# A change to a kernel

A Trainium2 kernel in raw Bass. Each change is traced through the code before it is run; then its result is given, and at the end why.

## The inputs

From the reference program:

~~~python
D_MODEL = 1024
BATCH = 1
SEQ = 512
DEPTH = 1
HEAD_DIM = 64
N_HEADS = 8
N_KV_HEADS = 2
GROUP = N_HEADS // N_KV_HEADS
WINDOW = 128
BLOCK = 128
ATTN_SCALE = HEAD_DIM ** -0.5
ATTN_WIDTH = N_HEADS * HEAD_DIM
KV_WIDTH = N_KV_HEADS * HEAD_DIM
CONV_GROUPS = 8
CONV_WIDTH = CONV_GROUPS * 64
CONV_K = 3
IN_WIDTH = ATTN_WIDTH + 2 * KV_WIDTH + 3 * CONV_WIDTH + 2 * D_MODEL
D_FF = 2816
FFN_CONV_K = 3
NORM_EPS = 1e-5
DEPTH_2 = 2
CHUNK = 64
MIX_WIDTH = D_MODEL
ATT_HEADS = 8
ATT_HEAD_DIM = 64
ATT_WIDTH = ATT_HEADS * ATT_HEAD_DIM
LEFT_CHUNKS = 8
BAND = (LEFT_CHUNKS + 1) * CHUNK
REL_CLIP = 256
RET_HEADS = 4
RET_HEAD_DIM = 128
RET_WIDTH = RET_HEADS * RET_HEAD_DIM
SPLIT_WIDTHS = (ATT_WIDTH, ATT_WIDTH, ATT_WIDTH, ATT_WIDTH,
                RET_WIDTH, RET_WIDTH, RET_WIDTH, RET_WIDTH)
IN_WIDTH_2 = sum(SPLIT_WIDTHS)
EPS = 1e-6
ROPE_BASE = 10000.0
NEG_INF = -1e30
_drawn_inputs = setup_inputs
def setup_inputs(seed=0):
    out = dict(first_inputs(seed))
    for name, value in second_inputs(seed + 1).items():
        if name != "x":
            out[name + "_2"] = value
    return out
def setup_inputs(seed=0):
    import zlib
    import numpy as np
    out = dict(_drawn_inputs(seed))
    spreads = {}
    factors = {'sinks': 7.599, 'ffn_norm': 2.922, 'rel_bias_2': 8.0, 'final_gain_2': 2.867}
    for name, (base, spread) in spreads.items():
        noise = np.random.default_rng([zlib.crc32(name.encode()), seed]).standard_normal(out[name].shape)
        drawn = base * np.exp(spread * noise) if base else spread * noise
        out[name] = __import__('jax').numpy.asarray(drawn.astype(out[name].dtype))
    for name, factor in factors.items():
        out[name] = (out[name] * factor).astype(out[name].dtype)
    return out
~~~

## The kernel

This version passes the check below. Parts that the changes do not touch are left out, as marked.

~~~python
from contextlib import ExitStack
import numpy as np
import concourse.bass as bass
from concourse import mybir
F32 = mybir.dt.float32
F32R = mybir.dt.float32r
I32 = mybir.dt.int32
ALU = mybir.AluOpType
ACT = mybir.ActivationFunctionType
P = 128
SEQ = 512
NB = SEQ // P
D = 1024
KT = D // P
# ... lines 15 to 19 left out
EPS1, EPS2 = 1e-5, 1e-6
RET_HEADS, RET_DIM = 4, 128
FF_PASSES = FT // 2
IN1, BRANCH, OUT1, UP, DOWN = 0, 34, 42, 50, 94
IN2, OUT2, LAYER_UNITS = 116, 148, 40
# ... lines 25 to 31 stand in the diff
ATT1 = 20
C_MIX, C_BIN, C_FFN, C_FIN, C_GAIN, C_FGAIN, C_CONV = 0, 8, 42, 50, 58, 74, 82
N_COLS = 94
THREE_FIRST, THREE_UNITS = 8, 15
def main_bank(u):
    layer_unit = (u - IN2) % LAYER_UNITS
    if u >= IN2 and THREE_FIRST <= layer_unit < THREE_FIRST + THREE_UNITS:
# ... lines 39 to 42 left out
def emptied(u):
    return u + 1 if u < DOWN else u - IN2 + DOWN + 8 + 1
# ... lines 45 to 57 left out
def two_pi_parts(scale):
    rest, parts = 2 * np.pi * scale, []
# ... lines 60 to 69 left out
):
# ... lines 71 to 81 left out
    ident = keep("ident", [P, P], F32)
# ... lines 83 to 86 left out
    raw = keep("raw", [P, 2, 8, 256], F32)
    w_hi = keep("w_hi", [P, 4, 8, P], F32R)
    w_lo = keep("w_lo", [P, 4, 8, P], F32R)
    h = keep("h", [P, KT, SEQ], F32)
    x_hi = keep("x_hi", [P, KT, SEQ], F32R)
    x_lo = keep("x_lo", [P, KT, SEQ], F32R)
# ... lines 93 to 110 left out
    r_tok = keep("r_tok", [P, 2, NB], F32)
    unused = keep("unused", [P, 1], F32)
    region = (placed[0] + K - 1) // K * K
    def at(name, shape, dt, kb):
        size = int(np.prod(shape[1:])) * 4
        end = region + int(kb * K) + size
        assert end <= 229344, (name, end - 229344)
        return nc.alloc_sbuf_tensor_at(name, shape, dt, offset=region + int(kb * K))
# ... lines 119 to 133 left out
    q1 = at("q1", [P, 4, SEQ], F32, 64)
# ... lines 135 to 137 left out
    v_raw = at("v_raw", [P, SEQ], F32, 82)
# ... lines 139 to 143 left out
    g_hi = at("g_hi", [P, FT, SEQ], F32R, 0)
    g_lo = at("g_lo", [P, FT, SEQ], F32R, 44)
    up_in = at("up_in", [P, 2, SEQ + 2], F32, 88)
    gate_y = at("gate_y", [P, 2, SEQ], F32, 92.0625)
# ... lines 148 to 154 stand in the diff
    rv = at("rv", [P, NB, SEQ], F32, 44)
    rel = at("rel", [P, 8, SEQ], F32, 52)
    decay = at("decay", [P, RET_HEADS, SEQ], F32, 68)
    cos_t = at("cos_t", [P, SEQ], F32, 92)
# ... lines 159 to 162 left out
    swapped = at("swapped", [P, SEQ], F32, 78)
# ... lines 164 to 173 left out
    main = [nc.alloc_psum_tensor(f"main{i}", [P, SEQ], F32) for i in range(4)]
    aux = [nc.alloc_psum_tensor(f"aux{i}", [P, SEQ], F32) for i in range(4)]
# ... lines 176 to 183 left out
    def sem(name):
        return nc.alloc_semaphore(name)
# ... lines 186 to 188 left out
    raw_loaded = [sem("raw_loaded0"), sem("raw_loaded1")]
# ... lines 190 to 194 left out
    hi_ready = sem("hi_ready")
    lo_ready = sem("lo_ready")
    unit_done = sem("unit_done")
    bank_empty = sem("bank_empty")
# ... lines 199 to 205 left out
    x_ready = sem("x_ready")
# ... lines 207 to 210 left out
    norm_inverted = sem("norm_inverted")
    root_ready = sem("root_ready")
    diagonal_ready = sem("diagonal_ready")
    factor_spread = sem("factor_spread")
    factor_ready = sem("factor_ready")
    decay_loaded = sem("decay_loaded")
# ... lines 217 to 222 stand in the diff
    conv_ready = sem("conv_ready")
    scored = sem("scored")
    peaked = sem("peaked")
    peak_ready = sem("peak_ready")
# ... lines 227 to 231 left out
    mixed_read = sem("mixed_read")
# ... lines 233 to 246 left out
    rotated = sem("rotated")
# ... lines 248 to 250 left out
    ret_read = sem("ret_read")
# ... lines 252 to 286 left out
    def snapped(engine, values):
        return [v if isinstance(v, int) else engine.snap(v) for v in values]
    def pass_taps(j, i):
        return taps[:].rearrange("p (j g i c) -> p j g i c", j=3, g=2, c=2)[:, j, :, bass.ds(i, 1), :]\
# ... lines 291 to 296 stand in the diff
        return i // NB, i % NB
    block_cm = nc.Block()
    block = block_cm.__enter__()
    @block.sync
    def _(sp):
        def panel(n, first, second):
            if n >= 2:
                sp.wait_ge(lo_ready, 2 * n - 2)
            load(n % 2, first, second)
        def load(slot, first, second):
            sp.dma_start(raw[:, slot, 0:4, :], first).then_inc(raw_loaded[slot], 16)
            sp.dma_start(raw[:, slot, 4:8, :], second).then_inc(raw_loaded[slot], 16)
        def projection(n, w, c0):
            panel(n, tile_rows(w, 0, 4, c0, 256), tile_rows(w, 4, 4, c0, 256))
        def x_chunk(c):
            sp.dma_start(x_rows[:, :, 256 * c:256 * c + 256],
                         x[0, :, 256 * c:256 * c + 256].rearrange("(b p) d -> p b d", p=P))\
                .then_inc(x_loaded[c], 16)
        def small_loads():
            rows = lambda v: v.rearrange("(t p) -> t p", p=P)
            sp.dma_start(vec_rows[C_BIN:C_FFN, :], rows(b_in[0])).then_inc(vec_loaded, 16)
            sp.dma_start(vec_rows[C_FFN:C_FIN, :], rows(ffn_norm[0])).then_inc(vec_loaded, 16)
            sp.dma_start(vec_rows[C_FIN:C_GAIN, :], rows(final_norm)).then_inc(vec_loaded, 16)
            sp.dma_start(vec_rows[C_GAIN:C_FGAIN, :],
                          norm_gain_2.rearrange("l (t p) -> (l t) p", p=P)).then_inc(vec_loaded, 16)
            sp.dma_start(vec_rows[C_FGAIN:C_CONV, :], rows(final_gain_2)).then_inc(vec_loaded, 16)
# ... lines 323 to 326 left out
            sp.dma_start(sink_cols[:], sinks.to_broadcast((P, 8))).then_inc(vec_loaded, 16)
            sp.dma_start(bias_rows[:], rel_bias_2.rearrange("l h r -> (l h) r")).then_inc(bias_loaded, 16)
# ... lines 329 to 331 left out
        for i in range(17):
# ... lines 333 to 338 left out
            if i == 6:
                sp.wait_ge(band_ready, 1)
                sp.dma_start(band_rows, band[:]).then_inc(band_stored, 16)
        for i in range(4):
            panel(BRANCH // 2 + i, tile_rows(w_attn_branch[0], 0, 4, 256 * i, 256),
                  tile_rows(w_conv_branch[0], 0, 4, 256 * i, 256))
        for i in range(4):
            projection(OUT1 // 2 + i, w_out[0], 256 * i)
        with sp.Fori(0, FF_PASSES) as i:
            counts = snapped(sp, [4 * i + UP - 2, 4 * i + UP])
            columns = snapped(sp, [256 * i, 256 * i + D_FF])
            for part in range(2):
                halves = [w_up[0][512 * j:512 * j + 512, bass.ds(columns[part], 256)]
                          .rearrange("(k p) c -> p k c", p=P) for j in range(2)]
                sp.wait_ge(lo_ready, counts[part])
                load((UP // 2 + part) % 2, *halves)
        for i in range(11):
            pair = []
            for j in (2 * i, 2 * i + 1):
                half, k = j // 11, 2 * (j % 11)
                rows = tile_rows(w_down[0], k, 2, 512 * half, 512)
                pair.append(rows.rearrange("p k (c n) -> p k c n", c=2))
            n = DOWN // 2 + i
            sp.wait_ge(lo_ready, 2 * n - 2)
            for j in range(2):
# ... lines 364 to 373 stand in the diff
            sp.wait_ge(out_ready, b + 1)
            sp.dma_start(out[0, b * P:(b + 1) * P, :], out_rows[:, b, :]).then_inc(out_stored, 16)
        sp.wait_ge(out_stored, 16 * NB)
    @block.tensor
    def _(pe):
        def products(u, bank, rows, right_hi, right_lo, first, last, waits=None):
            for j, r in enumerate(rows):
                if waits:
                    waits(j)
                hi, lo = w_hi[:, u % 4, r, :], w_lo[:, u % 4, r, :]
                pe.matmul(bank, hi, right_hi[j], start=first and j == 0, stop=False)
                pe.matmul(bank, hi, right_lo[j], start=False, stop=False)
                done = pe.matmul(bank, lo, right_hi[j], start=False, stop=last and j == len(rows) - 1)
            return done
        def operands_wait(u):
            pe.wait_ge(lo_ready, u + 1)
            if u >= 4:
                pe.wait_ge(bank_empty, emptied(last_use(u)))
        def project(u, phase, order=tuple(range(KT)), middle=None, hi=x_hi, lo=x_lo, ready=x_ready,
                    wait=False):
            operands_wait(u)
            bank = main[main_bank(u)][:]
            def tile_wait(j):
                if wait:
                    pe.wait_ge(ready, KT * phase + j + 1)
            for part in range(2):
                some = order[4 * part:4 * part + 4]
                done = products(u, bank, some, [hi[:, k, :] for k in some], [lo[:, k, :] for k in some],
                                part == 0, part == 1, lambda j, part=part: tile_wait(4 * part + j))
                if part == 0 and middle:
                    middle()
            done.then_inc(unit_done, 1)
        def sum_tokens(column, *squared):
            for b in range(NB):
                for j, tile in enumerate(squared):
                    done = pe.matmul(aux[3][:, column + b:column + b + 1], tile[:, b * P:(b + 1) * P],
                                     mean[:, 0:1], start=j == 0, stop=j == len(squared) - 1)
            return done
        def sum_norm(count, norms=1):
            pe.wait_ge(sq_added, count)
            if norms == 2:
                pe.wait_ge(final_added, KT)
            for which in range(norms):
                done = sum_tokens(NB * which, sum_sq[:, which, :])
            done.then_inc(norm_summed, 1)
# ... lines 419 to 422 left out
                             start=False, stop=True)
        def spread_factor(index):
            pe.wait_ge(diagonal_ready, index + 1)
# ... lines 426 to 434 stand in the diff
            if i >= 1:
                pe.wait_ge(mixed_read, i)
            for j, kb in enumerate(blocks):
                for half in range(2):
                    rows = slice(64 * half, 64 * half + 64)
                    done = pe.matmul(aux[3][rows, 0:P], value(kb, half),
                                     turned[:, half, j * P:(j + 1) * P],
                                     start=j == 0, stop=j == len(blocks) - 1)
            done.then_inc(mixed, 1)
        def turn(i, n, soft):
            if i >= 1:
                pe.wait_ge(turned_ready, i)
            for half in range(2):
                pe.wait_ge(probs_ready, 2 * i + half + 1)
                for j in range(n):
                    done = pe.transpose(turned_block(n, half, j),
                                        soft(i, half, n * P)[:, j * P:(j + 1) * P], ident[:])
                done.then_inc(probs_turned, 1)
# ... lines 453 to 468 left out
        pe.transpose(aux[3][:, 0:KT], vec_rows[0:KT, :], ident[0:KT, 0:KT]).then_inc(vec_turned, 1)
        def turn_x(k):
# ... lines 471 to 475 left out
            for b in range(NB):
                done = pe.transpose(aux[k % 4][:, b * P:(b + 1) * P], x_rows[:, b, k * P:(k + 1) * P],
                                    ident[:])
            done.then_inc(x_turned, 1)
        turn_x(0)
        turn_x(1)
        for k in range(KT):
            if k + 2 < KT:
                turn_x(k + 2)
            if k == 6:
# ... lines 486 to 488 left out
                for a in range(2):
                    done = pe.transpose(aux[0][:, 128 + 66 * a:194 + 66 * a], tap_rows[:, a, :],
                                        ident[0:66, 0:66])
                done.then_inc(vec_turned, 1)
            pe.wait_ge(x_ready, k + 1)
            for u in range(2):
                if k == 0:
                    pe.wait_ge(lo_ready, u + 1)
                done = products(u, main[u][:], [k], [x_hi[:, k, :]], [x_lo[:, k, :]], k == 0, k == KT - 1)
                if k == KT - 1:
                    done.then_inc(unit_done, 1)
        blocks1 = lambda s: [b for b in (s % NB - 1, s % NB) if b >= 0]
        query1 = lambda s: q1[:, s // NB, (s % NB) * P:(s % NB + 1) * P]
# ... lines 502 to 505 left out
        for u in range(IN1 + 2, BRANCH):
            if u == ATT1:
                pe.wait_ge(v_ready, 1)
            attends = ATT1 <= u < ATT1 + 10
            project(u, 0, middle=(lambda u=u: slot1(first_slot(u))) if attends
                    else (lambda: sum_norm(KT)) if u == 2 else None)
            if attends:
                slot1(first_slot(u) + 1)
            if u == 2:
# ... lines 515 to 521 stand in the diff
                pe.wait_ge(attn_ready, 4)
                pe.wait_ge(conv_ready, 4)
                pe.wait_ge(mixed_read, 16)
            products(u, main[u % 4][:], range(4), [attn_hi[:, k, :] for k in range(4)],
                     [attn_lo[:, k, :] for k in range(4)], True, True)
            products(u, aux[u % 4][:], range(4, 8), [conv_hi[:, k, :] for k in range(4)],
                     [conv_lo[:, k, :] for k in range(4)], True, True).then_inc(unit_done, 1)
        for u in range(OUT1, UP):
            project(u, 0, hi=merged_hi, lo=merged_lo, ready=merged_ready, wait=u == OUT1)
        for u in range(UP, UP + 4):
            project(u, 1, wait=u == UP)
            if u == UP:
                sum_norm(2 * KT)
            if u == UP + 1:
                spread_factor(1)
        with pe.Fori(1, FF_PASSES) as i:
            weights = snapped(pe, [4 * i + UP + part + 1 for part in range(4)])
            banks = snapped(pe, [4 * i + UP + part - 3 for part in range(4)])
            for part in range(4):
                u = UP + part
                pe.wait_ge(lo_ready, weights[part])
                pe.wait_ge(bank_empty, banks[part])
                products(u, main[u % 4][:], range(KT), [x_hi[:, k, :] for k in range(KT)],
                         [x_lo[:, k, :] for k in range(KT)], True, True).then_inc(unit_done, 1)
        for u in range(DOWN, IN2):
            panel, c = divmod(u - DOWN, 2)
            pe.wait_ge(lo_ready, u + 1)
            for j in (2 * panel, 2 * panel + 1):
                half, k = j // 11, 2 * (j % 11)
                if half == 1 and k == 0 and c == 0:
                    pe.wait_ge(bank_empty, emptied(DOWN - 1))
                pe.wait_ge(g_ready, k + 2)
                for ch in range(2):
                    bank = (main if half else aux)[2 * c + ch][:]
                    done = products(u, bank, [4 * (j % 2) + ch, 4 * (j % 2) + 2 + ch],
                                    [g_hi[:, k, :], g_hi[:, k + 1, :]], [g_lo[:, k, :], g_lo[:, k + 1, :]],
                                    k == 0, k == FT - 2)
            done.then_inc(unit_done, 1)
        blocks2 = lambda s: list(range(s % NB + 1))
        query2 = lambda s: q2[:, s // NB, (s % NB) * P:(s % NB + 1) * P]
        key2 = lambda s: k2[:, s // NB, 0:(s % NB + 1) * P]
        value2 = lambda s: (lambda kb, half: v2[:, kb, s // NB * P + 64 * half:s // NB * P + 64 * half + 64])
        for layer in range(LAYERS):
            u0 = IN2 + LAYER_UNITS * layer
            def slot2(s, layer=layer):
                attention_slot(s, 16 + 16 * layer, blocks2, query2, key2, value2, soft2, turned2)
            def ret_mix(r, layer=layer):
# ... lines 569 to 578 stand in the diff
            def ret_slot(r, layer=layer):
                n = 16 * layer + r
                if 1 <= r <= 16:
                    ret_mix(r - 1)
                if r >= 6 and (r - 6) % 4 == 0:
                    head = (r - 6) // 4
                    pe.wait_ge(ret_squared, 4 * layer + head + 1)
                    if head:
                        pe.wait_ge(ret_normed, 4 * layer + head)
                    sum_tokens(0, squares[:, head % 2, :]).then_inc(ret_summed, 1)
                if r < 16:
                    head, j = divmod(r, NB)
# ... lines 591 to 636 stand in the diff
                    spread_diagonal().then_inc(ret_spread, 1)
                project(u0 + 32 + i, layer, hi=y_hi, lo=y_lo, ready=y_ready, wait=i == 0,
                        middle=spread_last if i == 0 else None)
                if layer == LAYERS - 1 and i >= 1:
# ... lines 641 to 644 left out
                    for b in range(NB):
                        done = pe.transpose(aux[turn_out % 2][:, b * P:(b + 1) * P],
                                            scaled[:, turn_out % 2, b * P:(b + 1) * P], ident[:])
                    done.then_inc(out_turned, 1)
        pe.wait_ge(scaled_ready, KT)
        pe.wait_ge(out_copied, KT - 2)
        for b in range(NB):
            done = pe.transpose(aux[1][:, b * P:(b + 1) * P], scaled[:, 1, b * P:(b + 1) * P], ident[:])
        done.then_inc(out_turned, 1)
# ... lines 654 to 657 left out
    def _(act):
# ... lines 659 to 661 left out
        def preload(function):
            act.activation(unused[:], ident[:, 0:1], function)
        act.wait_ge(ident_ready, 1)
        preload(ACT.Copy)
        def split(u, loaded=None, done=None):
            if u >= UNITS:
                return
            n = u // 2
# ... lines 670 to 677 stand in the diff
        def square(n, k, two=False):
            last_use = n if n % KT == 0 else n - 1
            if last_use >= 1:
                act.wait_ge(sq_added, last_use)
            if two:
                if n > 2 * KT + 1:
                    act.wait_ge(final_added, n - 2 * KT - 1)
                act.activation(gained[:, n % 2, :], h[:, k, :], ACT.Square,
                               scale=cols[:, C_FIN + k:C_FIN + k + 1])
            act.activation(squares[:, n % 2, :], h[:, k, :], ACT.Square)\
                .then_inc(sq_ready, 1)
        def norm_root(index, norms):
            act.wait_ge(norm_inverted, index + 1)
            act.activation(r_tok[:, 0:norms, :], r_tok[:, 0:norms, :], ACT.Sqrt).then_inc(root_ready, 1)
        def spread(index, target):
            act.wait_ge(factor_spread, index + 1)
            act.activation(target[:], aux[3][:], ACT.Copy).then_inc(factor_ready, 1)
        def exps(i, n, soft, sink=None):
            for half in range(2):
                act.wait_ge(peak_ready, 2 * i + half + 1)
                negative = neg_peak[:, i % 2, half:half + 1]
                if sink is not None:
                    head = sink + half
# ... lines 701 to 705 left out
        def copy_turned(i, n, turned):
            if i >= 1:
                act.wait_ge(mixed, i)
            if n <= 2:
                act.wait_ge(probs_turned, 2 * i + 2)
                both = aux[2][:].rearrange("p (h s) -> p h s", h=2)
                done = act.activation(turned[:, :, 0:n * P], both[:, :, 0:n * P], ACT.Copy)
            else:
# ... lines 714 to 716 left out
                done = act.activation(turned[:, 1, 0:n * P], main[3][:, 0:n * P], ACT.Copy)
            done.then_inc(turned_ready, 1)
# ... lines 719 to 741 left out
        def attn_round(t):
            act.wait_ge(mixed_read, 4 * t + 4)
            act.activation(attn_hi[:, t, :], q1[:, t, :], ACT.Copy).then_inc(attn_hi_ready, 1)
        for u in range(IN1, BRANCH):
# ... lines 746 to 753 left out
            if u < 6:
                act.wait_ge(bank_empty, u + 1)
                row = q1[:, u, :] if u < 4 else k_raw[:] if u == 4 else v_raw[:]
                if u == 4:
                    steps.then(act.activation(row, row, ACT.Identity, bias=bias))
                    steps.settle()
                    for g in range(2):
                        for half in range(2):
                            done = act.activation(k_twice[64 * half:64 * half + 64, g, :],
# ... lines 763 to 780 left out
        def open_gates(m):
            act.wait_ge(bank_empty, 18 + 8 + m + 1)
            for g in range(2):
                tile = 8 * g + m
                done = act.activation(gates[:, tile, :], gates[:, tile, :], ACT.Sigmoid,
# ... lines 786 to 803 left out
        def finish_gate(part, count):
            target = gate_y[:, part, :]
# ... lines 806 to 811 left out
        def feed_forward(i, first):
# ... lines 813 to 820 left out
            for part in range(4):
# ... lines 822 to 831 left out
                act.activation((gate_y if part < 2 else val_y)[:, part % 2, :],
                               up_in[:, part % 2, 2:SEQ + 2], ACT.Copy,
                               scale=last_taps[:, 0, part // 2, part % 2:part % 2 + 1])\
# ... lines 835 to 849 left out
        for u in range(DOWN, IN2):
            act.wait_ge(unit_done, u + 1)
# ... lines 852 to 858 left out
            if panel in (5, 10):
                n0 = (0 if panel == 5 else 4) + 2 * c
                for n in (n0, n0 + 1):
                    k = DOWN_ORDER[n]
                    act.wait_ge(bank_empty, DOWN + n + 1)
# ... lines 864 to 870 left out
        for layer in range(LAYERS):
            u0 = IN2 + LAYER_UNITS * layer
            def slot2(s, layer=layer):
                attention_slot(s, 16 + 16 * layer, blocks2, soft2, turned2, lambda s: None)
            def ret_norm(head, layer=layer):
                act.wait_ge(ret_read, 4 * layer + head + 1)
                act.activation(squares[:, head % 2, :], rq[:, head, :], ACT.Square)\
                    .then_inc(ret_squared, 1)
            def ret_root(head, layer=layer):
                act.wait_ge(ret_inverted, 4 * layer + head + 1)
                act.activation(r_tok[:, 0, :], r_tok[:, 0, :], ACT.Sqrt).then_inc(ret_root_ready, 1)
            def slot(s, layer=layer):
                if ATT2 <= s < ATT2 + 19:
                    slot2(s - ATT2)
                r = s - 43
                if 4 <= r <= 16 and r % 4 == 0:
                    ret_norm(r // 4 - 1)
                if r >= 7 and (r - 7) % 4 == 0:
                    ret_root((r - 7) // 4)
            act.wait_ge(unit_done, u0)
# ... lines 891 to 893 left out
            act.dma_start(rel[:], src).then_inc(rel_loaded, 16)
            if layer == 0:
                act.dma_start(decay[:].rearrange("p h s -> p (h s)"),
# ... lines 897 to 913 stand in the diff
                slot(2 * i + 1)
                if i == 31:
                    preload(ACT.Silu)
# ... lines 917 to 927 stand in the diff
                    act.activation(gate2[:, u % 4, :], gate2[:, u % 4, :], ACT.Silu)\
                        .then_inc(silu_ready, 1)
                if i >= 25:
                    t = i - 25
                    act.wait_ge(y_made, 8 * layer + t + 1)
                    act.activation(y_hi[:, t, :], gate2[:, (u - 1) % 4, :], ACT.Copy)\
                        .then_inc(y_hi_ready, 1)
            act.wait_ge(y_made, 8 * layer + 8)
            act.activation(y_hi[:, 7, :], gate2[:, (u0 + 31) % 4, :], ACT.Copy).then_inc(y_hi_ready, 1)
            split(u0 + 35)
            if layer == LAYERS - 1:
                preload(ACT.Sqrt)
            for i in range(8):
                u = u0 + 32 + i
                act.wait_ge(unit_done, u + 1)
                split(u + 4)
                act.wait_ge(bank_empty, emptied(u))
# ... lines 945 to 947 left out
                else:
                    square(n, i)
                    if i >= 1:
                        act.wait_ge(out_turned, i)
                        act.activation(out_rows[:, :, (i - 1) * P:i * P],
                                       aux[(i - 1) % 2][:].rearrange("p (b d) -> p b d", b=NB), ACT.Copy)\
                            .then_inc(out_copied, 1)
        act.wait_ge(out_turned, KT)
        act.activation(out_rows[:, :, (KT - 1) * P:], aux[1][:].rearrange("p (b d) -> p b d", b=NB),
                       ACT.Copy).then_inc(out_copied, 1)
        norm_root(4, 1)
    @block.vector
    def _(dve):
        steps = Steps(dve, vector_step)
        def split(u, rounded=None, done=None):
            if u >= UNITS:
                return
            n = u // 2
# ... lines 966 to 972 stand in the diff
            dve.scalar_tensor_tensor(x_lo[:, k, :], h[:, k, :], gain, x_hi[:, k, :].bitcast(F32),
                                     ALU.mult, ALU.subtract).then_inc(x_ready, 1)
        def invert_norm(index, eps, two=False):
            dve.wait_ge(norm_summed, index + 1)
            steps.then(dve.tensor_scalar(r_tok[:, 0, :], aux[3][:, 0:NB], eps, None, ALU.add))
            steps.settle()
            if two:
                steps.then(dve.scalar_tensor_tensor(r_tok[:, 1, :], r_tok[:, 0, :], EPS2,
                                                    aux[3][:, NB:2 * NB], ALU.mult, ALU.add))
                steps.settle()
            norms = slice(0, 2 if two else 1)
            dve.reciprocal(r_tok[:, norms, :], r_tok[:, norms, :]).then_inc(norm_inverted, 1)
        def make_diagonal(which, ready=diagonal_ready):
            for b in range(NB):
                steps.then(dve.tensor_scalar(diag_hi[:, b, :], ident[:], r_tok[:, which, b:b + 1], None,
                                             ALU.mult))
            steps.settle()
            for b in range(NB):
                done = dve.scalar_tensor_tensor(diag_lo[:, b, :], ident[:], r_tok[:, which, b:b + 1],
                                                diag_hi[:, b, :].bitcast(F32), ALU.mult, ALU.subtract)
            done.then_inc(ready, 1)
        def apply_factor(u, target, scale=None):
            if scale is None:
                dve.tensor_tensor(target, main[main_bank(u)][:], factor[:], ALU.mult).then_inc(bank_empty, 1)
            else:
                dve.scalar_tensor_tensor(target, main[main_bank(u)][:], scale, factor[:], ALU.mult, ALU.mult)\
                    .then_inc(bank_empty, 1)
        def soften(i, n, table, scale, start, soft):
# ... lines 1001 to 1007 left out
            for half in range(2):
                dve.wait_ge(peaked, 2 * i + half + 1)
                dve.tensor_scalar(neg_peak[:, i % 2, half:half + 1], peak[:, i % 2, half:half + 1],
                                  -1.0, None, ALU.mult).then_inc(peak_ready, 1)
        def read_mixed(i, t, b, target):
            dve.wait_ge(mixed, i + 1)
            dve.tensor_copy(target[:, t, b * P:(b + 1) * P], aux[3][:, 0:P]).then_inc(mixed_read, 1)
# ... lines 1015 to 1098 left out
        for u in range(IN1, BRANCH):
# ... lines 1100 to 1105 left out
            target = targets[u] if u < 12 else targets[u - 6] if u < 18 else gates[:, u - 18, :]
# ... lines 1107 to 1269 left out
        for layer in range(LAYERS):
            u0 = IN2 + LAYER_UNITS * layer
# ... lines 1272 to 1281 left out
            def norm_head(head, layer=layer):
                dve.wait_ge(ret_spread, 4 * layer + head + 1)
                dve.tensor_tensor(rq[:, head, :], aux[3][:], rq[:, head, :], ALU.mult)\
                    .then_inc(ret_normed, 1)
            def ret_slot(r, layer=layer):
                n = 16 * layer + r
                if r < 16:
                    head, j = divmod(r, NB)
# ... lines 1290 to 1293 left out
                    dve.tensor_tensor(decayed[:, r % 2, 0:width], aux[r % 2][:, 0:width],
                                      decay[:, head, 0:width], ALU.mult).then_inc(ret_decayed, 1)
                if r >= 4 and r % 4 == 0 and r <= 16:
                    head = r // 4 - 1
                    dve.wait_ge(ret_mixed, 16 * layer + r)
                    dve.tensor_copy(rq[:, head, :], aux[2][:]).then_inc(ret_read, 1)
                if r >= 6 and (r - 6) % 4 == 0:
                    head = (r - 6) // 4
                    dve.wait_ge(ret_summed, 4 * layer + head + 1)
# ... lines 1303 to 1305 left out
                    dve.reciprocal(r_tok[:, 0, :], r_tok[:, 0, :]).then_inc(ret_inverted, 1)
# ... lines 1307 to 1311 left out
            def slot(s):
                if ATT2 <= s < ATT2 + 19:
                    if s == ATT2:
                        dve.wait_ge(masked, layer + 1)
                    slot2(s - ATT2)
                if s >= 43:
                    if s == 43 and layer == 0:
                        dve.wait_ge(decay_loaded, 16)
                    ret_slot(s - 43)
            def rotate_straight(n):
                dve.wait_ge(swap_ready, n + 1)
                dve.tensor_tensor(straight[:], straight[:], cos_t[:], ALU.mult)\
                    .then_inc(straight_ready, 1)
            def gate_tile(t, u, layer=layer):
                dve.wait_ge(silu_ready, 2 * 11 + 8 * layer + t + 1)
                source = q2[:, t, :] if t < 4 else rq[:, t - 4, :]
                if t >= 4:
                    dve.wait_ge(ret_normed, 4 * layer + t - 3)
                dve.tensor_tensor(gate2[:, u % 4, :], gate2[:, u % 4, :], source, ALU.mult)\
                    .then_inc(y_made, 1)
            def gate_rest(t, u, layer=layer):
                dve.wait_ge(y_hi_ready, 8 * layer + t + 1)
                dve.tensor_tensor(y_lo[:, t, :], gate2[:, u % 4, :], y_hi[:, t, :].bitcast(F32),
                                  ALU.subtract).then_inc(y_ready, 1)
            for i in range(32):
# ... lines 1337 to 1364 stand in the diff
                        dve.wait_ge(rotated, n)
                    apply_factor(u, straight[:])
                else:
# ... lines 1368 to 1377 stand in the diff
                    dve.scalar_tensor_tensor(h[:, k, :], h[:, k, :], cols[:, C_FIN + k:C_FIN + k + 1],
                                             swapped[:], ALU.mult, ALU.mult)
                if i >= 25:
# ... lines 1381 to 1384 left out
            gate_tile(7, u0 + 31)
            gate_rest(6, u0 + 30)
            dve.wait_ge(y_made, 8 * layer + 8)
            gate_rest(7, u0 + 31)
            split(u0 + 35)
            for i in range(8):
                u = u0 + 32 + i
                dve.wait_ge(unit_done, u + 1)
                split(u + 4)
                add_residual(u, i, main[u % 4][:])
# ... lines 1395 to 1397 left out
                else:
                    dve.wait_ge(bank_empty, emptied(u))
                    if i >= 2:
                        dve.wait_ge(out_turned, i - 1)
                    dve.tensor_scalar(scaled[:, i % 2, :], h[:, i, :], cols[:, C_FGAIN + i:C_FGAIN + i + 1],
                                      None, ALU.mult).then_inc(scaled_ready, 1)
            if layer < LAYERS - 1:
                dve.wait_ge(bank_empty, emptied(u0 + 39))
                input_rest(3 * KT + 7, 7, cols[:, C_GAIN + KT + 7:C_GAIN + KT + 8])
        invert_norm(4, EPS2)
        dve.wait_ge(root_ready, 5)
# ... lines 1409 to 1413 left out
    def _(pool):
# ... lines 1415 to 1429 left out
        def gather(n0, norms_read, tiles=KT):
            for k in range(tiles):
                tile = squares[:, k % 2, :]
                pool.wait_ge(sq_ready, n0 + k + 1)
# ... lines 1434 to 1437 left out
                else:
                    pool.wait_ge(sq_added, n0 + k)
# ... lines 1440 to 1444 left out
        pool.wait_ge(unit_done, UP)
        pool.memset(up_in[:, :, 0:2], 0.0).then_inc(ident_ready, 1)
        gather(2 * KT, 2)
        for layer in range(LAYERS):
            pool.wait_ge(rel_loaded, 16 * (layer + 1))
            pool.memset(rel[0:64, :, 0:64], MASKED).then_inc(masked, 1)
            for n in range(8 * layer, 8 * layer + 8):
                pool.wait_ge(swap_ready, n + 1)
                if n == 0:
                    pool.wait_ge(rotary_ready, 2)
# ... lines 1455 to 1461 stand in the diff
_INS = ["x", "mix_norm", "w_in", "b_in", "sinks", "conv_w", "w_attn_branch", "w_conv_branch", "w_out",
        "ffn_norm", "w_up", "ffn_conv_w", "w_down", "final_norm", "positions_2", "norm_gain_2",
        "w_in_2", "w_out_2", "rel_bias_2", "final_gain_2"]
_OUT = ((1, 512, 1024), "float32")
def kernel(**inputs):
# ... lines 1467 to 1472 left out
    for name in _INS:
        a = _np.ascontiguousarray(inputs[name])
        arrays[f"in_{name}_dram"] = a
        args.append(nc.dram_tensor(f"in_{name}_dram", a.shape, _mybir.dt.from_np(a.dtype),
                                   kind="ExternalInput").ap())
    shape, dtype = _OUT
    args.append(nc.dram_tensor("out_dram", shape, _mybir.dt.from_np(_np.dtype(dtype)),
                               kind="ExternalOutput").ap())
# ... lines 1481 to 1483 left out
~~~

## The check

Each version is built for the chip and then run in the instruction-level simulator with its race detector on. The run must end, and the outputs must be finite and agree with the reference within bounds. A version can fail by a data race, a semaphore race, a deadlock, NaN or inf, wrong values, a read of memory that it has not written, or a refusal by the build. The simulator fills memory that was never written with NaN and refuses most reads of bytes that still belong to an earlier tile.

## Change 1, to the kernel above

~~~diff
--- before.py
+++ after.py
@@ -25,7 +25,11 @@
 UNITS = IN2 + 2 * LAYER_UNITS
 LAYERS = 2
 IN1_TILES = [0, 1, 2, 3, 4, 5, 6, 7, 10, 11, 14, 15, 8, 9, 12, 13, 16, 17] + list(range(18, 34))
-IN2_PANELS = [256 * i for i in list(range(6)) + list(range(8, 14)) + [6, 7, 14, 15]]
+VALUE_UNITS = 8
+VALUE_COLUMNS = (1024, 3072)
+IN2_PANELS = [256 * i for i in (0, 2, 1, 3, 8, 10, 9, 11, 6, 7, 14, 15)]
+KEY_UNITS = (10, 11, 14, 15)
+ROTATED_TILES = ("q0", "q1", "k0", "k1", "q2", "q3", "k2", "k3")
 DOWN_ORDER = [0, 2, 1, 3, 4, 6, 5, 7]
 ATT2 = 22
 SPREAD_SLOTS = (9, 13, 17)
@@ -148,7 +152,6 @@
     val_y = squares
     q2 = at("q2", [P, 4, SEQ], F32, 0)
     k2 = at("k2", [P, 4, SEQ], F32, 8)
-    v2_raw = at("v2_raw", [P, 2, SEQ], F32, 16)
     v2 = at("v2", [P, NB, SEQ], F32, 20)
     rq = at("rq", [P, 4, SEQ], F32, 28)
     rk = at("rk", [P, 4, SEQ], F32, 36)
@@ -217,6 +220,7 @@
     pos_loaded = sem("pos_loaded")
     biased = sem("biased")
     v_turned = sem("v_turned")
+    value_rows_done = sem("value_rows_done")
     v_ready = sem("v_ready")
     conv_made = sem("conv_made")
     conv_hi_ready = sem("conv_hi_ready")
@@ -291,6 +295,15 @@
             .rearrange("p j g i c -> p j g (i c)")
     def tile_rows(w, k0, kn, c0, cn):
         return w[k0 * P:(k0 + kn) * P, c0:c0 + cn].rearrange("(k p) c -> p k c", p=P)
+    def in_rows(u):
+        return u >= IN2 and (u - IN2) % LAYER_UNITS < VALUE_UNITS
+    def raw_unit(u):
+        if in_rows(u):
+            return raw[:, u // 2 % 2, 4 * (u % 2):4 * (u % 2) + 4, :].rearrange("p r (a c) -> p (r a) c", a=2)
+        return raw[:, u // 2 % 2, :, (u % 2) * P:(u % 2 + 1) * P]
+    def weight_rows(u, k):
+        return [w[:, u % 4, 4 * (k % 2):4 * (k % 2) + 4, :].rearrange("p r c -> p (r c)")
+                for w in (w_hi, w_lo)]
     def first_slot(u):
         return 2 * (u - ATT1)
     def att_step(i):
@@ -364,10 +377,17 @@
                 dst = raw[:, n % 2, 4 * j:4 * j + 4, :].rearrange("p (k c) n -> p k (c n)", c=2)
                 src = pair[j].rearrange("p k c n -> p k (c n)")
                 sp.dma_start(dst, src).then_inc(raw_loaded[n % 2], 16)
+        def rows_panel(n, w, pair, column):
+            sp.wait_ge(lo_ready, 2 * n - 2)
+            for e in range(2):
+                sp.dma_start(raw[:, n % 2, 4 * e:4 * e + 4, :].rearrange("p (k r) c -> p k (r c)", k=2),
+                             tile_rows(w, 2 * (pair + e), 2, column, 512)).then_inc(raw_loaded[n % 2], 16)
         for layer in range(LAYERS):
             n0 = (IN2 + LAYER_UNITS * layer) // 2
-            for i in range(16):
-                projection(n0 + i, w_in_2[layer], IN2_PANELS[i])
+            for i in range(4):
+                rows_panel(n0 + i, w_in_2[layer], 2 * (i % 2), VALUE_COLUMNS[i // 2])
+            for i in range(4, 16):
+                projection(n0 + i, w_in_2[layer], IN2_PANELS[i - 4])
             for i in range(4):
                 projection(n0 + 16 + i, w_out_2[layer], 256 * i)
         for b in range(NB):
@@ -426,9 +446,9 @@
             if index == 3:
                 pe.wait_ge(factor_ready, 3)
             spread_diagonal().then_inc(factor_spread, 1)
-        def turn_v(source, index, bank):
+        def turn_v():
             for b in range(NB):
-                done = pe.transpose(bank[:, b * P:(b + 1) * P], source[:, b * P:(b + 1) * P], ident[:])
+                done = pe.transpose(aux[3][:, b * P:(b + 1) * P], v_raw[:, b * P:(b + 1) * P], ident[:])
             done.then_inc(v_turned, 1)
         def mix(i, step, blocks, value, turned):
             pe.wait_ge(turned_ready, i + 1)
@@ -515,7 +535,7 @@
                 spread_factor(0)
             if u == 6:
                 pe.wait_ge(biased, 6)
-                turn_v(v_raw, 0, aux[3])
+                turn_v()
         for u in range(BRANCH, OUT1):
             operands_wait(u)
             if u == BRANCH:
@@ -569,10 +589,8 @@
                 n = 16 * layer + r
                 head, j = divmod(r, NB)
                 pe.wait_ge(ret_decayed, n + 1)
-                if j == 0:
-                    if n:
-                        pe.wait_ge(ret_read, 4 * layer + head)
-                    pe.wait_ge(v_ready, 1 + 8 * layer + 4 + head + 1)
+                if j == 0 and n:
+                    pe.wait_ge(ret_read, 4 * layer + head)
                 pe.matmul(aux[2][:, j * P:SEQ], rv[:, j, head * P:(head + 1) * P],
                           decayed[:, r % 2, 0:SEQ - j * P], start=j == 0, stop=j == NB - 1,
                           skip_group_check=True).then_inc(ret_mixed, 1)
@@ -591,46 +609,59 @@
                     if n >= 2:
                         pe.wait_ge(ret_decayed, n - 1)
                     if j == 0:
-                        pe.wait_ge(rotated, 8 * layer + 4 + head + 1)
+                        pe.wait_ge(rotated, 8 * layer + ROTATED_TILES.index(f"k{head}") + 1)
                     pe.matmul(aux[r % 2][:, 0:SEQ - j * P], rk[:, head, j * P:(j + 1) * P],
                               rq[:, head, j * P:SEQ], start=True, stop=True).then_inc(ret_scored, 1)
                 if r in SPREAD_SLOTS:
                     pe.wait_ge(ret_diagonal, 4 * layer + SPREAD_SLOTS.index(r) + 1)
                     spread_diagonal().then_inc(ret_spread, 1)
-            for i in range(32):
+            def value_products(u, b, k):
+                bank = main[b][:]
+                hi, lo = weight_rows(u, k)
+                x, rest = [t[:, k, b * P:(b + 1) * P] for t in (x_hi, x_lo)]
+                pe.matmul(bank, x, hi, start=k == 0, stop=False)
+                pe.matmul(bank, rest, hi, start=False, stop=False)
+                return pe.matmul(bank, x, lo, start=False, stop=k == KT - 1)
+            for i in range(VALUE_UNITS):
+                u, pair = u0 + i, (2 * (i % 4), 2 * (i % 4) + 1)
+                pe.wait_ge(lo_ready, u + 1)
+                if i % 4 < 3:
+                    for k in pair:
+                        if i < 4:
+                            pe.wait_ge(x_ready, KT * (2 + layer) + (k + 1 if layer else 4 if k < 4 else 8))
+                        for b in range(NB):
+                            if k == 0:
+                                pe.wait_ge(bank_empty, emptied(u - 4 + b))
+                            done = value_products(u, b, k)
+                else:
+                    if i < 4:
+                        pe.wait_ge(x_ready, KT * (3 + layer))
+                    for b in range(NB):
+                        for k in pair:
+                            done = value_products(u, b, k)
+                        if b < NB - 1:
+                            done.then_inc(value_rows_done, 1)
+                done.then_inc(unit_done, 1)
+                if i == 1:
+                    sum_norm((3 + layer) * KT, 2 - layer)
+                if i == 3:
+                    spread_factor(2 + 2 * layer)
+                if i == 5 and layer == 0:
+                    spread_factor(3)
+            for i in range(VALUE_UNITS, 32):
                 u = u0 + i
-                def slot(s, i=i, layer=layer):
-                    if s % 2 == 0 and 9 <= s // 2 <= 12 or s % 2 == 0 and 21 <= s // 2 <= 24:
-                        t = s // 2 - 9 if s // 2 <= 12 else s // 2 - 21 + 4
-                        pe.wait_ge(bank_empty, emptied(u0 + s // 2 - 1))
-                        if t == 4:
-                            pe.wait_ge(mixed_read, 16 * (layer + 2))
-                        if t != 0:
-                            pe.wait_ge(v_ready, 1 + 8 * layer + t)
-                        turn_v(v2_raw[:, (s // 2 - 1) % 2, :], t, aux[3])
+                def slot(s, layer=layer):
                     if ATT2 <= s < ATT2 + 19:
-                        if s == ATT2 + 3:
-                            pe.wait_ge(v_ready, 1 + 8 * layer + 4)
+                        t, b = att_step(s - ATT2)
+                        if s < ATT2 + 16 and b == 0:
+                            pe.wait_ge(bank_empty, emptied(u0 + KEY_UNITS[t]))
                         slot2(s - ATT2)
                     if s >= 43:
-                        if s == 49:
-                            pe.wait_ge(v_ready, 1 + 8 * layer + 8)
                         ret_slot(s - 43)
-                order = tuple(DOWN_ORDER) if layer == 0 else tuple(range(KT))
-                def middle(i=i, layer=layer):
+                def middle(i=i):
                     slot(2 * i)
-                    if i == 1 and layer == 1:
-                        sum_norm(4 * KT)
-                    if i == 2 and layer == 1:
-                        spread_factor(4)
-                    if i == 3 and layer == 0:
-                        spread_factor(3)
-                project(u, 2 + layer, order=order, wait=i == 0, middle=middle)
+                project(u, 2 + layer, middle=middle)
                 slot(2 * i + 1)
-                if i == 1 and layer == 0:
-                    sum_norm(3 * KT, 2)
-                if i == 2 and layer == 0:
-                    spread_factor(2)
             for i in range(8):
                 def spread_last(layer=layer):
                     pe.wait_ge(ret_diagonal, 4 * layer + RET_HEADS)
@@ -670,8 +701,7 @@
             act.wait_ge(raw_loaded[n % 2], 32 * (n // 2 + 1) if loaded is None else loaded)
             if u >= 4:
                 act.wait_ge(unit_done, u - 3 if done is None else done)
-            act.activation(w_hi[:, u % 4, :, :], raw[:, n % 2, :, (u % 2) * P:(u % 2 + 1) * P],
-                           ACT.Copy).then_inc(hi_ready, 1)
+            act.activation(w_hi[:, u % 4, :, :], raw_unit(u), ACT.Copy).then_inc(hi_ready, 1)
         def input_tile(n, k, gain):
             act.activation(x_hi[:, k, :], h[:, k, :], ACT.Copy, scale=gain).then_inc(x_hi_ready, 1)
             square(n, k)
@@ -897,17 +927,20 @@
                               constants[:, 0:RET_HEADS * SEQ]).then_inc(decay_loaded, 16)
             for i in range(32):
                 u = u0 + i
-                if 9 <= i <= 12 or 21 <= i <= 24:
-                    t = i - 9 if i <= 12 else i - 21
-                    act.wait_ge(v_turned, 1 + 8 * layer + (t if i <= 12 else 4 + t) + 1)
-                    target = (v2 if i <= 12 else rv)[:, :, t * P:(t + 1) * P]
-                    act.activation(target, aux[3][:].rearrange("p (b d) -> p b d", b=NB), ACT.Copy)\
-                        .then_inc(v_ready, 1)
+                if i == 3:
+                    act.wait_ge(root_ready, 3 + layer)
+                    for b in range(NB):
+                        if b < NB - 1:
+                            act.wait_ge(value_rows_done, 6 * layer + b + 1)
+                        else:
+                            act.wait_ge(unit_done, u + 1)
+                        act.activation(v2[:, b, :], main[b][:], ACT.Copy,
+                                       scale=r_tok[:, 1 - layer, b:b + 1]).then_inc(bank_empty, 1)
                 slot(2 * i)
-                if 13 <= i < 21:
+                if 17 <= i < 25:
                     act.wait_ge(bank_empty, emptied(u - 1))
-                    if layer or i > 13:
-                        act.wait_ge(rotated, 8 * layer + i - 13)
+                    if layer or i > 17:
+                        act.wait_ge(rotated, 8 * layer + i - 17)
                     act.activation(swapped[0:64, :], straight[64:128, :], ACT.Copy)
                     act.activation(swapped[64:128, :], straight[0:64, :], ACT.Copy)\
                         .then_inc(swap_ready, 1)
@@ -917,11 +950,12 @@
                 act.wait_ge(unit_done, u + 1)
                 if i < 31:
                     split(u + 4)
-                if i == 0:
+                if i == 1:
                     norm_root(2 + layer, 2 - layer)
+                if i == 3:
                     spread(2 + 2 * layer, factor)
-                    if layer == 0:
-                        spread(3, swapped)
+                if i == 5 and layer == 0:
+                    spread(3, swapped)
                 if i >= 24:
                     n = 8 * layer + i - 24
                     act.wait_ge(bank_empty, emptied(u))
@@ -966,7 +1000,7 @@
             dve.wait_ge(hi_ready, u + 1 if rounded is None else rounded)
             if u >= 4:
                 dve.wait_ge(unit_done, u - 3 if done is None else done)
-            dve.tensor_tensor(w_lo[:, u % 4, :, :], raw[:, n % 2, :, (u % 2) * P:(u % 2 + 1) * P],
+            dve.tensor_tensor(w_lo[:, u % 4, :, :], raw_unit(u),
                               w_hi[:, u % 4, :, :].bitcast(F32), ALU.subtract).then_inc(lo_ready, 1)
         def input_rest(n, k, gain):
             dve.wait_ge(x_hi_ready, n + 1)
@@ -1337,28 +1371,27 @@
                 u = u0 + i
                 slot(2 * i)
                 slot(2 * i + 1)
-                if 13 <= i < 21:
-                    rotate_straight(8 * layer + i - 13)
+                if 17 <= i < 25:
+                    rotate_straight(8 * layer + i - 17)
+                if i == 7:
+                    for b in range(NB):
+                        if b < NB - 1:
+                            dve.wait_ge(value_rows_done, 6 * layer + 3 + b + 1)
+                        else:
+                            dve.wait_ge(unit_done, u + 1)
+                        dve.tensor_scalar(rv[:, b, :], main[b][:], r_tok[:, 1 - layer, b:b + 1], None,
+                                          ALU.mult).then_inc(bank_empty, 1)
                 dve.wait_ge(unit_done, u + 1)
-                if i == 0:
-                    split(u + 4)
-                    invert_norm(2 + layer, EPS2 if layer else EPS1, two=layer == 0)
-                    dve.wait_ge(root_ready, 3 + layer)
-                    make_diagonal(1 - layer)
-                    dve.wait_ge(factor_ready, 3 + 2 * layer)
-                    if layer == 0:
-                        make_diagonal(0)
-                if i < 4:
-                    apply_factor(u, q2[:, i, :], 0.125)
-                elif i < 8:
-                    apply_factor(u, k2[:, i - 4, :])
-                elif i < 12 or 20 <= i < 24:
-                    v_tile = i - 8 if i < 12 else i - 16
-                    if v_tile >= 2:
-                        dve.wait_ge(v_turned, 8 * layer + v_tile)
-                    apply_factor(u, v2_raw[:, i % 2, :])
-                elif i < 20:
-                    n = 8 * layer + i - 12
+                if i < VALUE_UNITS:
+                    pass
+                elif i < 16:
+                    t = 2 * ((i - 8) // 4) + i % 2
+                    if i % 4 < 2:
+                        apply_factor(u, q2[:, t, :], 0.125)
+                    else:
+                        apply_factor(u, k2[:, t, :])
+                elif i < 24:
+                    n = 8 * layer + i - 16
                     if n == 0:
                         dve.wait_ge(rotary_ready, 2)
                     if n:
@@ -1368,10 +1401,19 @@
                     if i >= 28:
                         dve.wait_ge(y_ready, 8 * layer + i - 27)
                     apply_factor(u, gate2[:, u % 4, :])
-                if 0 < i < 31:
+                if i < 31:
                     split(u + 4)
-                if layer == 0 and 2 <= i < 10:
-                    k = i - 2
+                if i == 1:
+                    invert_norm(2 + layer, EPS2 if layer else EPS1, two=layer == 0)
+                    dve.wait_ge(root_ready, 3 + layer)
+                    make_diagonal(1 - layer)
+                if i == 4 and layer == 0:
+                    dve.wait_ge(factor_ready, 3)
+                    make_diagonal(0)
+                if i == 7 and layer:
+                    dve.wait_ge(factor_ready, 5)
+                if layer == 0 and 6 <= i < 14:
+                    k = i - 6
                     if k == 0:
                         dve.wait_ge(factor_ready, 4)
                         dve.wait_ge(x_ready, 3 * KT)
@@ -1455,7 +1497,8 @@
                 steps.then(pool.tensor_tensor(swapped[:], swapped[:], sin_t[:], ALU.mult))
                 steps.settle()
                 pool.wait_ge(straight_ready, n + 1)
-                target = (rq if n % 8 < 4 else rk)[:, n % 4, :]
+                kind, head = ROTATED_TILES[n % 8]
+                target = (rq if kind == "q" else rk)[:, int(head), :]
                 pool.tensor_tensor(target, straight[:], swapped[:], ALU.add).then_inc(rotated, 1)
             gather((3 + layer) * KT, 3 + layer, tiles=KT if layer < LAYERS - 1 else KT - 1)
     block_cm.__exit__(None, None, None)
~~~

### Trace

1. Hunks in order.
- Constants: new `IN2_PANELS` (12 panels), `VALUE_UNITS`, `VALUE_COLUMNS`, `KEY_UNITS`, `ROTATED_TILES`.
- SBUF: `v2_raw` goes. Semaphores: `value_rows_done` comes.
- Helpers `in_rows`, `raw_unit`, `weight_rows`.
- sync: `rows_panel` loads whole 512-column rows for units 0..7 of a layer.
- tensor: `turn_v` serves only `v_raw`; `ret_mix` and `slot` lose `v_ready` and `mixed_read` waits; `value_products` fills `main[0..3]` token-major; norm and spread calls move.
- scalar: split view; `v2` copied from `main` at i=3; swaps move to 17..24; spreads move.
- vector: split view; `rv` from `main` at i=7; new tile map; factors and the `h` fold move.
- gpsimd: rotated target by name.

2. Column map. Old panels gave q, k, v at 0, 512, 1024, `rq`, `rk`, `rv` at 2048, 2560, 3072, then gates. Units 8,9 now load column 0 (q0, q1); 10,11 column 512 (k0, k1); 12,13 column 256; 14,15 column 768. `t = 2 * ((i - 8) // 4) + i % 2` gives 0,1,0,1,2,3,2,3, which matches. Units 16..23 load 2048, 2560, 2304, 2816: q0 q1 k0 k1 q2 q3 k2 k3, equal to `ROTATED_TILES`. Gates stay at 24..31.

3. Weight layout. Panel i=0 has pair 0: e=0 puts tiles 0,1 in raw rows 0..3, e=1 puts tiles 2,3 in rows 4..7. `raw_unit` takes rows `4 * (u % 2)` onward, [P,4,256] viewed as [P,8,128], the shape of `w_hi[:, u % 4]`. Its first 512 elements are the even tile, which `weight_rows` takes with `4*(k%2)`. Unit i=1 multiplies k=2,3; unit 3 multiplies 6,7. IN2=116 and 156 are even, so slots agree. Each panel still adds 32 to `raw_loaded`. The matmul is [128,128] stationary by [128,512] moving, one full bank, both F32R: legal.

4. Result layout. `main[b]` has tokens of block b on partitions and 512 value columns. `v2[:, b, :]` and `rv[:, b, :]` are read as `v2[:, kb, dims]` and `rv[:, j, head*P...]`. The scale must be per token: `r_tok[:, 1 - layer, b:b+1]`, the same row that `make_diagonal(1 - layer)` spreads. The pointer scalar is [P,1] in SBUF, legal on both engines.

5. Do the bank counts hold? Layer 0, i=0: `emptied(u - 4 + b)` = 99..102. DOWN makes 94+8=102, its last four for main[0..3] in `DOWN_ORDER`, so 99+b frees bank b. The v2 copies add 103..106; i=4 waits 103+b at k=0. The rv reads add 107..110. Unit 8 onward waits `emptied(last_use(u))`; `last_use` is in omitted lines, but emptied(u0+4+b)=107+b is exactly the read of bank b. Unit 10 adds 113. Layer 1 starts at 139+b, with 152%4=0, so it matches too.

6. Two engines now raise `bank_empty`: can a wait be met by mixed increments? Scalar's 103 follows PE i=3, behind PE's wait for 102. Vector's 107 follows PE i=7, behind the wait for 106. The increments are therefore totally ordered.

7. `value_rows_done`: three at i=3 and three at i=7, six per layer. Scalar waits 6·layer+1..3, vector 6·layer+4..6, and each takes `unit_done` for b=3. Each read starts only once PE has left that bank, and later PE writes go to other banks; the Trainium skill (PSUM) counts a collision only within one bank and quadrant.

8. x waits. Layer 0: 20 for k<4 covers the order 0,2,1,3; 24 covers the rest. Layer 1: 24+k+1 in natural order. Unit 3 waits for all.

9. Norm chain, layer 0. PE i=1 sums into aux[3], whose DOWN use was emptied before 102. Vector i=1 inverts, scalar i=1 roots, vector builds the diagonal (`diagonal_ready` 3), PE i=3 spreads, scalar i=3 copies (`factor_ready` 3). Vector i=4 waits 3 and builds the second; PE i=5 spreads; scalar i=5 copies it to `swapped`. Vector i=6 waits 4. Scalar's v2 copies need only `root_ready` 3, made by its own i=1. PE i=4 needs `lo_ready` from vector i=0, which `if i < 31` keeps. No cycle appears. Layer 1 waits `factor_ready` 5 at i=7, before first use at 8.

10. `swapped` is read by the `h` fold until i=13; scalar overwrites it at i=17 behind the emptying of unit 16, later on the vector queue. Closed. `r_tok[:, 0]` is rewritten only from r=6, s=49.

11. Attention operands. s=22 falls in i=11's middle and waits for unit 10; s=26 waits for 11, s=30 (i=15) for 14, s=34 (i=17) for 15. Vector i=14 runs slots 28,29, which PE has issued, and then unit 14, so slot 30 is not circular. v2 is covered by PE's wait for 106, q by earlier vector counts. Main[3] is used by the turns only after 113, hence after 110.

12. Removed waits. `mixed_read` 16*(layer+2) guarded aux[3]. Its next writer is `sum_tokens` at r=6, waiting `ret_squared`, which follows `ret_read`, a vector instruction after the last `read_mixed`. Aux[2] is free through `turned_ready`; the score banks through the probabilities PE waited for before the last mix. rv is covered by 113. First mix against the spreads: scalar copied aux[3] before any `turned_ready`.

13. Rotation. Vector applies unit 16+n and rotates at i=17+n; scalar swaps at i=17+n. k0 needs count 3 (unit 18) and s=43 is at i=21. Head 1: count 4 at s=47. Head 2: count 7 at s=51, i=25, rotated by vector i=23 after slots 46,47; these need PE s=47, which needs count 4 only. Head 3: count 8 at i=27, rotated at vector i=24 after r=6, which needs PE s=49. PE s=49 needs `ret_squared` 1, from scalar slot 47. No cycle. The last swap at i=24 precedes scalar's gate wait.

14. Space. v2 at 20..28 KiB is written at i=3, rv at 44..52 KiB at i=7, both after DOWN finished with `g_hi` and `g_lo`. The printed neighbours (rq, rk, rel, decay, swapped) do not overlap them. Placement of `soft2`, `turned2` and the rotary scratch is in omitted lines. rv is now live during attention, formerly not: this residue cannot be decided here.

15. Weighing. Counts, layouts and orders all close on printed lines. The riskiest new access is the rewrite of `main[b]` at i=4 while scalar drains it, closed by `pe.wait_ge(bank_empty, emptied(u - 4 + b))`. The longer life of rv beside unseen buffers is the remaining doubt; it would show as a race or a refused read. The forecast is a pass.

Verdict before the run: it passes the check (chance of passing: 80 in 100).

### Result

The version passed the check. It also gave the right result on a Trainium2 chip.

## Why change 1 passed

A near version failed with a data race:

~~~text
RaceCondition: Single-core race (core 0)
READ(r_tok_75) without proper synchronization with prior op WRITE(r_tok_75) which is Activation instruction #416, but this READ is only synchronized with Activation instructions through #415.
Prior Instruction I-6706 : ACT Activation wait:S[norm_inverted]>=3 out=[dt.float32@r_tok_75_set:[[8, 128], [1, 8]]] in=[dt.float32@r_tok_75_set:[[8, 128], [1, 8]], 0, 1, 0] func=ActivationFunctionType.Sqrt  update:S[root_ready]++1
[cut]
~~~

From that version to this one:

~~~diff
--- before.py
+++ after.py
@@ -929,4 +929,5 @@
                 u = u0 + i
                 if i == 3:
+                    act.wait_ge(root_ready, 3 + layer)
                     for b in range(NB):
                         if b < NB - 1:
~~~

The riskiest new read is Scalar's `scale=r_tok[:, 1 - layer, b:b+1]` in the `v2` copies at i=3. Scalar itself wrote that tile at i=1, in `norm_root(2 + layer, 2 - layer)`, so only queue order stands between the in-place `Sqrt` and the read. `act.wait_ge(root_ready, 3 + layer)` makes the read follow the `Sqrt`'s completion: root_ready 3 in layer 0, 4 in layer 1.

The near version lacks only that line. Its message names the prior write as the `Sqrt` that waits `norm_inverted` >= 3 and updates `root_ready`, which is index 2 of layer 0. The reader was synchronized through Activation #415, one short of #416. The printed part of the message does not name the reader. It is likely the first `v2` copy, since that line alone cured the race. The other users are guarded: Vector runs `dve.wait_ge(root_ready, 3 + layer)` at i=1, before both `make_diagonal` and its later `rv` scaling.

The message reports a read not synchronized with the `Sqrt`; that the cure is a wait in Scalar's own queue shows that on Scalar a read after Scalar's own write needs a wait or an explicit drain. The Trainium skill (VectorE: DVE Perf Modes) also reports stale `scale` reads on ScalarE with no semaphore between consecutive operations. Here the `split` for unit u0+6 lies between, and the near version on a chip is not run.

The trace in hindsight. The forecast was right. Steps 5, 6 and 7 closed the bank hand-over; recounted, 99..102, 103..106, 107..110 and 113 agree with `emptied`. Step 9 came nearest the decisive place: "Scalar's v2 copies need only `root_ready` 3, made by its own i=1". It did not ask whether Scalar's own order suffices, nor quote the wait, and step 15 ranked the bank rewrite as riskiest instead. So the risk the near version exposes was touched but not tested. Step 14 left the longer life of `rv` beside unprinted buffers open; the pass settles that for this version, as the chip run also gave the right result.

To carry over. When a change makes an engine read, as a per-partition scale, a tile that the same engine wrote earlier, look for a wait that covers that write's completion, or an explicit drain, before the read, even with other instructions between.
